# A change to a kernel

A Trainium2 kernel in Tile. Each change is traced through the code before it is run; then its result is given, and at the end why.

## The inputs

From the reference program:

~~~python
D_MODEL = 1024
BATCH = 1
SEQ = 256
DEPTH = 2
HEAD_DIM = 64
ROPE_DIM = HEAD_DIM // 4
ROPE_THETA = 500000.0
Q_BLOCK = 128
FOX_HEADS = D_MODEL // (2 * HEAD_DIM)
NSA_HEADS = D_MODEL // (2 * HEAD_DIM)
NSA_KV_GROUPS = 2
NSA_HPG = NSA_HEADS // NSA_KV_GROUPS
CMP_BLOCK = 32
CMP_STRIDE = 16
CMP_HIDDEN = 2 * HEAD_DIM
SLC_BLOCK = 64
SLC_TOPK = 16
WINDOW = 512
DIFF_HEADS = D_MODEL // (2 * HEAD_DIM)
MEM_TOKENS = 256
MEM_HEADS = 4
D_FF = 256 * math.ceil(8 * D_MODEL / 3 / 256)
N_EVEN = (DEPTH + 1) // 2
N_ODD = DEPTH // 2
RMS_EPS = 1e-6
FOX_W = FOX_HEADS * HEAD_DIM
NSA_W = NSA_HEADS * HEAD_DIM
NSA_KV_W = NSA_KV_GROUPS * HEAD_DIM
EVEN_SPLITS = (FOX_W, FOX_W, FOX_W, FOX_HEADS, NSA_W) + (NSA_KV_W,) * 6 + (3 * NSA_HEADS,)
EVEN_IN = sum(EVEN_SPLITS)
MIX_W = FOX_W + NSA_W
DIFF_QK_W = DIFF_HEADS * 2 * HEAD_DIM
DIFF_V_W = DIFF_HEADS * 2 * HEAD_DIM
ODD_IN = 2 * DIFF_QK_W + DIFF_V_W
MEM_W = MEM_HEADS * HEAD_DIM
GRID_W = 64
EPS = 1e-6
NA_HEADS = 8
def setup_inputs(seed=0):
    out = dict(first_inputs(seed))
    for name, value in second_inputs(seed + 1).items():
        if name != "x":
            out[name + "_2"] = value
    return out
def setup_inputs(seed=0):
    import zlib
    import numpy as np
    out = dict(_drawn_inputs(seed))
    spreads = {}
    factors = {'ev_cmp_pos_k': 8.0,
     'ev_cmp_pos_v': 3.152,
     'od_subln_g': 4.622,
     'ffn1_norm_2': 4.678,
     'na_q_norm_2': 8.0,
     'na_k_norm_2': 8.0,
     'na_rpb_2': 26.411,
     'gla_gf_bias_2': 55.808,
     'gla_gb_bias_2': 57.512,
     'gla_out_norm_2': 7.679,
     'mla_cq_norm_2': 8.0,
     'mla_ckv_norm_2': 6.295,
     'mla_q_norm_2': 8.0,
     'mla_k_norm_2': 8.0,
     'ffn2_norm_2': 4.799,
     'gla_gf_up_2': 8.0,
     'gla_gb_up_2': 8.0}
    for name, (base, spread) in spreads.items():
        noise = np.random.default_rng([zlib.crc32(name.encode()), seed]).standard_normal(out[name].shape)
        drawn = base * np.exp(spread * noise) if base else spread * noise
        out[name] = __import__('jax').numpy.asarray(drawn.astype(out[name].dtype))
    for name, factor in factors.items():
        out[name] = (out[name] * factor).astype(out[name].dtype)
    return out
~~~

## The kernel

This version passes the check below. Parts that the changes do not touch are left out, as marked.

~~~python
import functools
import itertools
import math
from contextlib import ExitStack, contextmanager
import numpy as np
import concourse.bass as bass
import concourse.tile as tile
from concourse import bacc, mybir
from concourse.bass_utils import run_bass_kernel_spmd
from concourse.masks import make_identity
F32 = mybir.dt.float32
F32R = mybir.dt.float32r
# ... lines 13 to 27 left out
HEAD, TAIL = 4, 6
AHEAD = 8
POINTS = "0123456789abc"
HOLD = {
    "even": "0115556666669abb",
    "odd": "346888899999aabb",
    "mix": "----------------",
    "mem0": "---125667889abcc",
# ... lines 36 to 42 stand in the diff
    out = []
    for n0 in range(0, N, nn):
        for k0 in range(0, K // 128, kk):
            for k in range(k0, k0 + kk, PIECE // nn):
# ... lines 47 to 62 left out
def pack_even(w, wo):
    c = np.cumsum([0, 512, 512, 512, 8, 512, 128, 128, 128, 128, 128, 128, 24])
    fq, fk, fv, fl, nq, kc, vc, ks, vs, kw, vw, gl = [w[:, c[i]:c[i + 1]] for i in range(12)]
# ... lines 66 to 81 left out
def pack_mix(w):
    c = np.cumsum([0, 512, 512, 512, 256, 256, 512, 512, 16, 16, 256, 256, 64, 3072])
    nq, nk, nv, gq, gk, gv, gr, gf, gb, cq, ckv, kr, gt = [w[:, c[i]:c[i + 1]] for i in range(13)]
# ... lines 85 to 87 left out
    return np.concatenate(out), np.concatenate([b for i in (0, 1, 2) for b in blocks(gt[:, i * D:(i + 1) * D], 8, 512)])
# ... lines 89 to 99 left out
def pack_rpb(rpb):
    tok = np.arange(256)
    r, c = tok // 64, tok % 64
    c0 = np.clip(c - 8, 0, 48)
    ok = (c[None, :] >= c0[:, None]) & (c[None, :] < c0[:, None] + 16)
    dr = np.broadcast_to(r[None, :] - r[:, None] + 7, (256, 256))
# ... lines 106 to 112 stand in the diff
    g["mem"] = a["mem"][0]
    g["pos"] = np.ascontiguousarray(a["positions"][0].reshape(2, 128).T)
    inv = (500000.0 ** (-np.arange(8) / 8.0)).astype(np.float32)
    g["inv"] = np.ascontiguousarray(np.broadcast_to(np.concatenate([inv, inv]), (128, 16)))
# ... lines 117 to 133 left out
    half = 32
# ... lines 135 to 138 left out
    for l in range(2):
# ... lines 140 to 145 left out
        cols = [np.concatenate([naq, naq]), np.concatenate([nak, nak]), a["gla_out_norm_2"][l]]
# ... lines 147 to 154 left out
        br = []
# ... lines 156 to 160 left out
class Net:
    def __init__(self, ctx, tc, ins, out):
        self.tc, self.nc, self.ins, self.out = tc, tc.nc, ins, out
        p = lambda name, bufs, **kw: ctx.enter_context(tc.tile_pool(name=name, bufs=bufs, **kw))
        self.const = p("const", 1)
        self.wraw = p("wraw", 4)
        self.slots = p("slots", 5)
        self.act = p("act", 2)
        self.small = p("small", 20)
        self.ps = p("ps", 4, space=PSUM)
# ... lines 171 to 190 left out
    def point(self, act, dve):
        self.points.append((act, dve))
    def hold_next(self, name, points):
        self.hold = [points[POINTS.index(c)] if c != "-" else () for c in HOLD[name]]
    def tile(self, shape, dt, tag, bufs=None):
        if tag == "half-":
            tag, bufs = "half", BUFS["half"][0]
        elif tag in BUFS:
            n = BUFS[tag]
            bufs = n[bool(self.side)]
            tag += self.side if tag not in ("P", "PT") else ""
        return self.act.tile(shape, dt, name=self.name(tag), tag=tag, bufs=bufs)
    def c(self, shape, name, dt=F32):
        n = math.prod(shape[1:]) * (2 if dt == BF else 4)
        self.const_bytes += -(-n // 32) * 32
        return self.const.tile(shape, dt, name=name)
    def sm(self, n=1):
        return self.small.tile([128, 16], F32, name=self.name("sm"), tag="sm" + self.side)[:, :n]
    def bank(self, tag):
# ... lines 210 to 227 stand in the diff
        n = k * 256
# ... lines 229 to 242 left out
        for _ in range(2):
# ... lines 244 to 258 left out
        self.identb = c([128, 128], "identb", BF)
# ... lines 260 to 265 left out
        cm = self.tile([128, 128], F32, "half")
        nc.gpsimd.memset(cm, 0.0)
        self.sel(cm, [[-1, 128]], 0, 1, NEG)
        self.causal = c([128, 128], "causal", BF)
        nc.vector.tensor_copy(self.causal, cm)
    def sel(self, dst, pat, base, mult, fill=0.0):
        self.nc.gpsimd.affine_select(dst, dst, pattern=pat, compare_op=ALU.is_ge, fill=fill, base=base,
                                     channel_multiplier=mult)
    def rows(self, dst, src, off=0, queue=None):
        n = dst.shape[-1]
        (queue or self.nc.gpsimd).dma_start(dst, bass.AP(tensor=src.tensor, offset=src.offset + off, ap=[[0, 128], [1, n]]))
    def gain(self, name, i, queue=None):
        g = self.u(i)
        self.rows(g, self.ins[name], queue=queue)
# ... lines 280 to 287 left out
        raw = self.wraw.tile([128, PIECE], F32, name=self.name("raw"), tag="raw")
        self.nc.sync.dma_start(raw[:, :n], bass.AP(tensor=src.tensor, offset=src.offset + off, ap=[[n, 128], [1, n]]))
        st[1] = off + 128 * n
# ... lines 291 to 294 left out
        for k0 in range(0, kk, per):
# ... lines 296 to 307 left out
    def split(self, hi, lo, src, scale=1.0):
# ... lines 309 to 316 left out
        mm = self.nc.tensor.matmul
        mm(out, a[0], b[0], start=first, stop=False)
        mm(out, a[0], b[1], start=False, stop=False)
        mm(out, a[1], b[0], start=False, stop=last)
    def mmx(self, out, w, k, first, last):
        mm = self.nc.tensor.matmul
# ... lines 323 to 327 left out
    def evac(self, dst, src, scale=1.0):
        self.flip ^= 1
        if self.flip or not isinstance(scale, float):
            a = self.nc.scalar.activation(dst, src, AF.Copy, scale=scale)
        elif scale == 1.0:
            a = self.nc.vector.tensor_copy(dst, src)
        else:
            a = self.nc.vector.tensor_scalar(dst, src, scale, None, op0=ALU.mult)
        self.last_evac = a.ins
    def rsq(self, parts, n=1):
# ... lines 338 to 347 left out
        junk = self.tile([128, 512], F32, "xn")
# ... lines 349 to 353 left out
        junk = self.tile([128, 512], F32, "xn")
# ... lines 355 to 357 left out
    def transposes(self, src, m):
        v = self.bank("t" if self.side else "u").rearrange("p (k n) -> p k n", k=4)
        for j in range(m):
            self.nc.tensor.transpose(v[:, j], src[:, j * 128:(j + 1) * 128], self.identf)
        return v[:, :m]
    def transpose_split(self, xT, src, t, k0, scale=1.0):
# ... lines 364 to 367 left out
    def prenorm(self, xT, t, g, src=None, later=False):
# ... lines 369 to 374 left out
            xn = self.tile([128, 512], F32, "xn")
# ... lines 376 to 388 left out
            yn = self.tile([128, 512], F32, "xn")
# ... lines 390 to 408 left out
    def projT(self, st, xT, evac):
        w = self.chunk(st, KT, 256)
        for c in range(2):
            ps = self.bank("a")[:, :256]
            for i in range(KT):
                self.mm3(ps, self.cut(w[i], c * 128, 128), (xT[0][:, i], xT[1][:, i]), i == 0, i == KT - 1)
            evac(c, ps)
# ... lines 416 to 431 left out
    def ffn(self, st, xT, finish):
# ... lines 433 to 437 left out
        tq = lambda t: slice(t * 128, (t + 1) * 128)
        hpair = lambda: [self.tile([128, 2, 256], F32R, n) for n in ("P", "PT")]
        def swiglu(g, u):
            sg, hh = (self.tile([128, 256], F32, "half") for _ in range(2))
# ... lines 442 to 445 left out
        def down(t, f, w, hT, hs=range(2)):
# ... lines 447 to 457 left out
                v = self.tile([128, 256], F32, "half")
# ... lines 459 to 466 left out
        hs = [hpair() for _ in range(HEAD // 2)]
# ... lines 468 to 489 left out
        hs = [hpair() for _ in range(TAIL // 2)]
# ... lines 491 to 498 left out
    def softmax(self, S, bias=None):
        nc = self.nc
        n, w = S.shape[1], S.shape[2]
        P = self.tile([128, 512], F32, "P")
        P = P[:, :n * w].rearrange("p (n w) -> p n w", n=n)
        if bias is not None:
            nc.sync.dma_start(P, bias)
        nm, su, r = self.sm(n), self.sm(n), self.sm(n)
        if bias is None:
            nc.vector.reduce_max(nm, S, axis=AX.X, negate=True)
            src = S
        else:
            m = self.sm(n)
            for i in range(n):
                nc.vector.tensor_tensor_reduce(P[:, i], S[:, i], P[:, i], 1.0, -3e38, ALU.add, ALU.max,
                                               m[:, i:i + 1])
            nc.vector.tensor_scalar(nm, m, -1.0, None, op0=ALU.mult)
            src = P
        for i in range(n):
            a = nc.scalar.activation(P[:, i], src[:, i], AF.Exp, bias=nm[:, i:i + 1], accum_out=su[:, i:i + 1])
        self.exp = a.ins
        nc.vector.reciprocal(r, su)
        return P, r
    def scaled(self, P, r):
        for i in range(P.shape[1]):
            d = self.nc.vector.tensor_scalar(P[:, i], P[:, i], r[:, i:i + 1], None, op0=ALU.mult)
        self.point(self.exp, d.ins)
    def probsT(self, P):
        m = P.shape[-1] // 128
        ps = self.transposes(P, m)
        PT = self.tile([128, 4, 128], F32, "PT")
        self.evac(PT[:, :m], ps)
        if self.points:
# ... lines 532 to 565 stand in the diff
        nc.sync.dma_start(pi, self.ins["pos"])
        nc.vector.tensor_copy(pf, pi)
        inv = c([128, 16], "inv")
        nc.sync.dma_start(inv, self.ins["inv"])
# ... lines 570 to 572 left out
        r1 = two - h1
# ... lines 574 to 576 left out
        for dst, shift in ((self.ss, 0.0), (self.cc, 0.25)):
# ... lines 578 to 593 left out
        a, b = (self.tile([128, 8, 16], F32, "half")[:, :nh] for _ in range(2))
# ... lines 595 to 600 left out
    def even_consts(self):
        nc, c = self.nc, self.c
        ps = self.tile([128, 4, 128], F32, "tok")
# ... lines 604 to 623 left out
        z = self.tile([128, 512], F32, "xn")
# ... lines 625 to 629 left out
        self.lfm = c([128, 2, 2, 8], "lfm")
# ... lines 631 to 633 left out
        for s in "kv":
            self.c2[s], self.cp[s] = c([128, 64], "c2" + s), c([128, 16], "cp" + s)
            nc.sync.dma_start(self.c2[s], self.ins["c2" + s])
            nc.sync.dma_start(self.cp[s], self.ins["cp" + s])
    def even(self, xT, finish, filler):
        nc = self.nc
        mm = nc.tensor.matmul
# ... lines 641 to 653 stand in the diff
            tk = self.tile([128, 512], F32, "tok")
            self.rope(hd(tk), hd(ps), t, 8)
            self.evac(qT2[:, :, t * 128:(t + 1) * 128], self.transposes(tk, 4), 0.125)
        self.proj(st, xT, KT, (512, evq))
        with self.chain():
            self.compress(kk, v5)
            fl, fa = (self.tile([128, 2, 8], F32, n, 1) for n in ("fl", "fa"))
            gt = self.tile([128, 2, 32], F32, "gt", 1)[:, :, :24]
            for t in range(2):
                nc.vector.tensor_add(fl[:, t], kk[t][:, 384:392], self.fb)
                nc.scalar.activation(gt[:, t], kk[t][:, 392:416], AF.Tanh, scale=0.5)
            nc.vector.tensor_scalar(gt, gt, 1.0, 0.5, op0=ALU.add, op1=ALU.mult)
            nc.scalar.activation(fa, fl, AF.Abs)
# ... lines 667 to 674 stand in the diff
                mm(cps[0:8, i, 128:256], self.lfm[:, 0, i], self.ones, start=True, stop=False)
                mm(cps[0:8, i, 128:256], self.lfm[:, 1, i], self.triu, start=False, stop=True)
            self.split(self.cE[0][0:8], self.cE[1][0:8], cps[0:8], -1.0)
            oT = self.pair(0, KT)
            for t in range(2):
                S = self.bank("s")[:, :128].rearrange("p (n w) -> p n w", w=16)
# ... lines 681 to 686 left out
                P = self.tile([128, 8, 16], F32, "half")
# ... lines 688 to 694 left out
                PcT = self.probsT(self.flat(P))
                O = self.bank("o").rearrange("p (k n) -> p k n", k=4)
                for u in self.causal_units():
# ... lines 698 to 711 stand in the diff
                            mm(o, self.vcbd[:, 2 * p + h], PcT[:, 0], start=True, stop=False)
# ... lines 713 to 725 stand in the diff
        def bias(o, p, w):
            for e in self.cE:
                mm(o, self.pairsel[:, p], e[:, :, :w], start=False, stop=False)
        with self.chain():
# ... lines 730 to 746 stand in the diff
        filler()
        self.projy(self.stream("ev_out"), oT, KT, finish)
    def compress(self, kk, v5):
        nc = self.nc
        mm = nc.tensor.matmul
        kd = self.q4(3)
        for t in range(2):
            dup = self.tile([128, 512], F32, "tok")
# ... lines 755 to 774 left out
        x, u = (self.tile([128, 256], F32, "half")[0:64] for _ in range(2))
# ... lines 776 to 779 left out
        nc.scalar.activation(u, u, AF.Tanh, scale=math.sqrt(2.0 / math.pi))
# ... lines 781 to 785 left out
        gv = self.tile([128, 4, 32], F32, "half")
# ... lines 787 to 800 left out
        lp = self.tile([128, 256], F32, "half")
        self.rows(lp, self.ins["lam"], queue=nc.sync)
        pr = self.tile([128, 2, 64], F32, "half")
# ... lines 804 to 810 left out
        self.lamc = c([128, 1], "lamc")
# ... lines 812 to 816 left out
    def odd(self, xT, finish, filler):
        nc = self.nc
        mm = nc.tensor.matmul
        self.mode("ring")
        st = self.stream("od_in")
# ... lines 822 to 824 left out
        def norm(O, t, half):
            of = O.rearrange("p k n -> p (k n)")
            r = self.rsq([self.ssqh(of, 4, 128)], 4)
            on = self.tile([128, 512], F32, "tok")
            nc.vector.tensor_mul(on.rearrange("p (k n) -> p k n", k=4), O,
# ... lines 830 to 841 stand in the diff
                self.evac(qT[:, :, t * 128:(t + 1) * 128], self.transposes(tk, 4), 0.125)
            V = self.v2(2 * half + 1)
# ... lines 844 to 864 stand in the diff
                        f()
# ... lines 866 to 872 stand in the diff
                        late.append(functools.partial(norm, O, t, half))
                        if half == 1 and i == 2:
                            late.pop()()
        filler()
        self.projy(self.stream("od_out"), oT, KT, finish)
# ... lines 878 to 887 stand in the diff
        ms = self.ins["mem"].rearrange("(t p) d -> t p d", t=2)
# ... lines 889 to 892 left out
        for t in range(2):
            self.prenorm(mT, 0, g, self.u(u[t]))
            ps = self.bank("a")
            for i in range(KT):
                self.mm3(ps, (mT[0][:, i], mT[1][:, i]), w[i], i == 0, i == KT - 1)
# ... lines 898 to 906 stand in the diff
        wq = self.chunk(self.stream(f"memq{l}"), KT, 256)
        self.gains()
        wo = self.chunk(self.stream(f"memo{l}"), 2, 1024)
# ... lines 910 to 916 stand in the diff
                self.evac(tk, ps, self.factor[t])
# ... lines 918 to 933 stand in the diff
                    for i in range(2):
                        self.mm3(y[n], (oT[0][:, i, tq(t)], oT[1][:, i, tq(t)]), self.cut(wo[i], n * 512, 512), i == 0,
                                 i == 1)
            self.point(*finish(t, y))
# ... lines 938 to 942 left out
        self.tri = c([128, 4, 128], "tri")
        nc.gpsimd.memset(self.tri, 1.0)
        for i, (step, base) in enumerate(((1, 0), (-1, -1), (-1, 0), (1, -1))):
# ... lines 946 to 956 left out
    def mix_loads(self, l):
        nc = self.nc
        self.cols = self.tile([128, 9], F32, "cols", 2)
# ... lines 960 to 963 left out
        rg = self.tile([128, 2, 64], F32, "rg", 1)
# ... lines 965 to 976 left out
    def na_qk(self, ps):
        nc = self.nc
        r = self.rsq([self.ssqh(ps, 8, 64)], 8)
        tk = self.tile([128, 512], F32, "tok")
        nc.vector.tensor_mul(tk.rearrange("p (h d) -> p h d", h=8), ps.rearrange("p (h d) -> p h d", h=8),
                             r[:, :, None].to_broadcast([128, 8, 64]))
        return self.transposes(tk, 4)
    def mix(self, l, xT, finish):
        nc = self.nc
        mm = nc.tensor.matmul
        self.mode("ring")
# ... lines 988 to 1006 stand in the diff
        def latent(t, ps, k0, c0):
            r = self.rsq([self.ssq(ps[:, :256], 256)])
            tk = self.tile([128, 256], F32, "half")
# ... lines 1010 to 1013 left out
        def ev1(t, ps):
            self.evac(kr[:, t], ps[:, 256:320])
            self.evac(gl[:, t], ps[:, 320:352])
            latent(t, ps, 0, 3)
# ... lines 1018 to 1024 stand in the diff
            def ev(n):
                def f(t, ps):
                    G[n, t] = self.tile([128, 512], F32, "tok")
# ... lines 1028 to 1043 left out
        steps, gla = self.gla_proj(st, xT, gl)
        y = [yna, None, None]
        todo = list(range(4))
        for c in MIX:
            if c == "M":
                with self.chain():
                    mla = self.mla_proj(l, cT, kr)
# ... lines 1051 to 1059 left out
            elif c == "b":
                self.proj(br, y[n // 2], 4, (512, branch(n // 2, G, n % 2, False)))
            else:
                steps[c]()
# ... lines 1064 to 1084 stand in the diff
    def rot(self, dst, x, i, t, n):
        nc = self.nc
        a = self.tile([128, 4, 64], F32, "half-")[:, :n]
# ... lines 1088 to 1094 left out
    def mla_proj(self, l, cT, kr):
        nc = self.nc
        mm = nc.tensor.matmul
        tq = lambda t: slice(t * 128, (t + 1) * 128)
        cols = self.cols
        cq = (cT[0][:, 0:2], cT[1][:, 0:2])
# ... lines 1101 to 1107 stand in the diff
        bc = lambda r, d: r[:, :, None].to_broadcast([128, 4, d])
        def nope(dst, t, ps, r, gcol):
            tk = self.tile([128, 512], F32, "tok")
# ... lines 1111 to 1116 left out
        for t in range(2):
            ps = self.bank("s")
            mul(ps, t, ckv, w, 0, 512)
            kk = self.sm(4)
            nc.vector.tensor_scalar(kk, self.ssqh(ps, 4, 192), self.ssq(kr[:, t], 192), None, op0=ALU.add)
            r = self.rsq([kk], 4)
            nope(knT, t, ps, r, cols[:, 8:9])
            kro = self.tile([128, 1, 64], F32, "kro", 2)
# ... lines 1125 to 1131 stand in the diff
        w = self.chunk(st, 2, 768)
        for t in range(2):
            ps, pr = self.bank("s"), self.bank("s")[:, :256]
# ... lines 1135 to 1137 left out
            nope(qnT, t, ps, r, cols[:, 7:8])
            qx = self.tile([128, 4, 64], F32, "half-")
            nc.vector.tensor_mul(qx, h4(pr), bc(r, 64))
# ... lines 1141 to 1166 stand in the diff
        nc = self.nc
# ... lines 1168 to 1174 stand in the diff
                nc.tensor.transpose(ps[0:32, 0:128], gl[:, t], self.identf)
                self.evac(self.gT[0:32, tq(t)], ps[0:32, 0:128])
            la = self.v2(4)
# ... lines 1178 to 1183 left out
            nc.scalar.activation(la, la, AF.Ln, bias=1.0)
            nc.vector.tensor_sub(ls, ls, la)
        def evqk(t, ps):
# ... lines 1187 to 1204 stand in the diff
        h42 = lambda a: a.rearrange("p (h e d) -> p h e d", h=4, e=2)
        dps = self.bank("u")[:, :16].rearrange("p (h c) -> p h c", h=4)
# ... lines 1207 to 1210 left out
        nc.scalar.activation(dec, dps, AF.Exp, scale=1.0 / 16.0)
        qeT = self.q4(4)
        S = self.u(0, 2).rearrange("p (h c v) -> p h c v", h=4, c=4)
# ... lines 1214 to 1216 left out
        def step(r, h, c, prev, u):
            nc.vector.scalar_tensor_tensor(S[r, h, c], S[r, h, prev], dec[r, h, prev:prev + 1], u, op0=ALU.mult,
                                           op1=ALU.add)
        for t in range(2):
# ... lines 1221 to 1225 left out
            for i in range(3):
                E = self.tile([128, 512], F32, "tok")
                nc.scalar.activation(E, eb if i == 2 else cb, AF.Exp, scale=-1.0 / 16.0 if i == 1 else 1.0 / 16.0)
                c = 0 if i == 0 else 256
                v = qk[:, t, c:c + 256].rearrange("p (h d) -> p h d", h=4)[:, :, None, :].to_broadcast([128, 4, 2, 64])
                nc.vector.tensor_mul(h42(E), h42(E), v)
# ... lines 1232 to 1271 stand in the diff
                for i in range(2):
                    o = O[i * 64:i * 64 + 64, h]
# ... lines 1274 to 1277 left out
            tk = self.tile([128, 512], F32, "tok")
# ... lines 1279 to 1283 left out
    def run(self, stages):
        nc = self.nc
# ... lines 1286 to 1293 stand in the diff
            nxt = {}
            def gains():
                v = {"even": 6, "odd": 6, "mem": 2}.get(kind, 0)
# ... lines 1297 to 1349 left out
for _l in range(2):
    STAGES += [("ffn", f"f1{_l}", f"f1n{_l}", 0.5), ("mix", _l, f"mn{_l}", 1.0), ("ffn", f"f2{_l}", f"f2n{_l}", 0.5)]
def build(tc, ins, out, stages=None):
# ... lines 1353 to 1359 stand in the diff
    with tile.TileContext(nc, schedule_with_timeline_sim=True) as tc:
        build(tc, ins, out)
    r = run_bass_kernel_spmd(nc, [arrays], core_ids=[0])
    return r.results[0]["out_0_dram"].reshape(1, 256, D)
~~~

## The check

Each version is built for the chip and then run in the instruction-level simulator with its race detector on. The run must end, and the outputs must be finite and agree with the reference within bounds. A version can fail by a data race, a semaphore race, a deadlock, NaN or inf, wrong values, a read of memory that it has not written, or a refusal by the build. The simulator fills memory that was never written with NaN and refuses most reads of bytes that still belong to an earlier tile. Tile gives a tile its slot at its first write; tiles of one tag take their slots in the order in which the code first writes them, while other ready work may be reordered; a deadlock over slots is found when the kernel is built. The race detector takes semaphore waits and drains, with what follows from them, as order. Queue order serves between TensorE's matmuls and transposes, except in the row-tile case below; on another engine it does not order a compute instruction's write after an earlier compute instruction's read, whatever the distance. It also counts as data races, when nothing orders them, two engines on one PSUM bank and 32-partition quadrant, reads included; two matmuls from different row tiles of one tiling mode into one bank and quadrant; and two Pool instructions in which different Q7 cores both read or both write the same 16 partitions, the cores being counted from each operand's start partition. A wait on an engine's compute instruction covers its earlier compute instructions. Most reads of SBUF or PSUM bytes last written under another tensor's name are refused, padding included.

## Change 1, to the kernel above

~~~diff
--- before.py
+++ after.py
@@ -36,7 +36,7 @@
     "mem1": "1235566779abbbcc",
 }
 MIX = "lqvrgBbgbMAgbgb"
-BUFS = {"tok": (3, 2), "half": (3, 2), "xn": (2, 1), "P": (3, 3), "PT": (3, 3)}
+BUFS = {"tok": (3, 2), "half": (3, 2), "xn": (2, 1), "P": (4, 4), "PT": (4, 4)}
 H8 = (0, 4, 1, 5, 2, 6, 3, 7)
 def blocks(w, kk, nn):
     K, N = w.shape
@@ -106,7 +106,7 @@
     dc = np.where(ok, c[None, :] - c[:, None] + 15, 31)
     padded = np.full((8, 15, 32), NEG, np.float32)
     padded[:, :, :31] = rpb
-    return np.ascontiguousarray(padded[:, dr, dc].reshape(4, 2, 2, 128, 256).transpose(0, 2, 3, 1, 4))
+    return np.ascontiguousarray(padded[:, dr, dc].reshape(2, 2, 2, 2, 128, 256).transpose(0, 3, 2, 4, 1, 5))
 def lay_out(a):
     g = {}
     g["x"] = a["x"][0]
@@ -210,18 +210,14 @@
         return self.ps.tile([128, 512], F32, name=self.name("ps_" + tag), tag=tag, bufs=1 if tag in "tu" else 2)
     def slot(self, tag, dt):
         return self.slots.tile([128, 2048], dt, name=self.name(tag), tag=tag, bufs=RING if tag == "ring" else SLOTS)
-    def begin(self, na, nr, nk=()):
+    def begin(self, na, nr):
         nc = self.nc
         self.A = [self.slot("slot", F32) for _ in range(na)]
         self.R = [self.slot("slot", F32R) for _ in range(nr)]
-        self.K = [self.slot("slot", F32).rearrange("p (a b n) -> p a b n", a=4, b=2) for _ in nk]
         for a in self.A:
             nc.gpsimd.memset(a[:, 0:1], 0.0)
         for r in self.R:
             nc.vector.tensor_copy(r[:, 0:1], self.zero)
-        for k, n in zip(self.K, nk):
-            nc.gpsimd.memset(k[0:64, :n, 1], 0.0)
-            nc.gpsimd.memset(k[64:128, :n, 0], 0.0)
     def u(self, i, n=1):
         return self.A[i // 2][:, i % 2 * 1024:(i % 2 + n) * 1024]
     def pair(self, i, k):
@@ -532,34 +528,46 @@
             act, dve = self.points[-1]
             self.point(*((self.last_evac, dve) if self.flip else (act, self.last_evac)))
         return PT
+    def probs(self, Ss, biases=(None, None)):
+        PTs = []
+        for S, bias in zip(Ss, biases):
+            P, r = self.softmax(S, bias)
+            self.scaled(P, r)
+            PTs.append(self.probsT(self.flat(P)))
+        return PTs
     def flat(self, P):
         return P.rearrange("p n w -> p (n w)")
     def q4(self, i):
         return self.u(i).rearrange("p (k n) -> p k n", k=4)
     def v2(self, i):
         return self.u(i).rearrange("p (t n) -> p t n", t=2)
-    def kpair(self, kb, k0, v, t):
-        m = v.shape[1]
-        s = slice(t * 128, t * 128 + v.shape[2])
-        for i in range(2):
-            h = slice(i * 64, (i + 1) * 64)
-            self.evac(kb[h, k0:k0 + m, i, s], v[h])
     def causal_units(self):
-        return [(0, 128, (0, 1)), (0, 128, (2, 3))] + [(1, 256, (p,)) for p in range(4)]
-    def score_unit(self, unit, qT, kb, extra=None, mask=True):
+        return [(0, 128, (0, 1, 2, 3)), (1, 256, (0, 1)), (1, 256, (2, 3))]
+    def score_unit(self, unit, qT, kT, extra=None, mask=True):
         mm = self.nc.tensor.matmul
         t, w, prs = unit
-        S = self.bank("s").rearrange("p (n w) -> p n w", w=w)
+        n = len(prs)
+        S = [self.bank("s")[:, :n * w].rearrange("p (n w) -> p n w", w=w) for _ in range(2)]
         q = slice(t * 128, (t + 1) * 128)
         for i, p in enumerate(prs):
-            o = S[:, 2 * i:2 * i + 2]
-            mm(o, qT[:, p, q], kb(p)[:, :, :w], start=True, stop=not mask)
+            for h in range(2):
+                r = slice(h * 64, h * 64 + 64)
+                mm(S[h][:, i], qT[r, p, q], kT(p)[r, :w], start=True, stop=not mask)
+        for h in range(2):
             if extra:
-                extra(o, p, w)
+                for i in range(0, n, 2):
+                    extra(S[h][:, i:i + 2], prs[i] + h, w)
             if mask:
-                mm(o[:, :, w - 128:], self.identb, self.causal[:, None, :].to_broadcast([128, 2, 128]), start=False,
+                mm(S[h][:, :, w - 128:], self.identb, self.causal[:, None, :].to_broadcast([128, n, 128]), start=False,
                    stop=True)
-        return S[:, :2 * len(prs)]
+        return S
+    def weigh(self, O, V, PTs, prs, nb, c0=0):
+        for i, p in enumerate(prs):
+            for h in range(2):
+                for b in range(nb):
+                    c = c0 + p * 128 + h * 64
+                    self.nc.tensor.matmul(O[h * 64:h * 64 + 64, p], V[:, b, c:c + 64], PTs[h][:, i * nb + b], start=b == 0,
+                                          stop=b == nb - 1)
     def rope_consts(self):
         nc, c = self.nc, self.c
         pi, pf = c([128, 2], "pos_i", I32), c([128, 2], "pos_f")
@@ -641,13 +649,13 @@
         self.mode("ring")
         st = self.stream("ev_in")
         hd = lambda a: a.rearrange("p (h d) -> p h d", d=64)
-        kb2, kb = self.K
+        kT, kT2 = self.q4(8), self.u(9)[:, :512].rearrange("p (b n) -> p b n", b=2)
         kk = [self.u(2)[:, t * 416:(t + 1) * 416] for t in range(2)]
         v5 = self.u(1)[:, :768].rearrange("p (t n) -> p t n", t=2)
         def evk(t, ps):
             self.rope(hd(kk[t][:, 0:384]), hd(ps[:, 0:384]), t, 6)
             self.evac(kk[t][:, 384:416], ps[:, 384:416])
-            self.kpair(kb2, 0, self.transposes(kk[t][:, 128:384], 2), t)
+            self.evac(kT2[:, :, t * 128:(t + 1) * 128], self.transposes(kk[t][:, 128:384], 2))
         self.proj(st, xT, KT, (416, evk), (384, lambda t, ps: self.evac(v5[:, t], ps)), tags="ao")
         qT2 = self.q4(0)
         def evq(t, ps):
@@ -667,8 +675,9 @@
             nc.scalar.activation(fa, fa, AF.Exp, scale=-1.0)
             nc.scalar.activation(fa, fa, AF.Ln, bias=1.0)
             nc.vector.tensor_scalar(fl, fl, 0.0, None, op0=ALU.min)
+            by = lambda a: a.rearrange("p t (a b c) -> p t a b c", a=2, b=2)
             for i in range(2):
-                nc.vector.tensor_sub(self.lfm[:, :, i, i::2], fl[:, :, i::2], fa[:, :, i::2])
+                nc.vector.tensor_sub(by(self.lfm[:, :, i])[:, :, :, :, i], by(fl)[:, :, :, i], by(fa)[:, :, :, i])
             cps = self.bank("t").rearrange("p (a b) -> p a b", a=2)
             for i in range(2):
                 mm(cps[0:8, i, 0:128], self.lfm[:, 0, i], self.triu, start=True, stop=True)
@@ -698,14 +707,15 @@
                     if u[0] != t:
                         continue
                     w, prs = u[1:]
-                    PTs = []
+                    PTs = [[], []]
                     for br in range(2):
-                        S = self.score_unit(u, qT2, lambda p: kb2[:, br])
-                        P, r = self.softmax(S)
-                        r2 = self.sm(r.shape[-1])
-                        nc.vector.tensor_mul(r2, r, gt[:, t, 8 + 8 * br + 2 * prs[0]:8 + 8 * br + 2 * prs[-1] + 2])
-                        self.scaled(P, r2)
-                        PTs.append(self.probsT(self.flat(P)))
+                        for h, S in enumerate(self.score_unit(u, qT2, lambda p: kT2[:, br])):
+                            P, r = self.softmax(S)
+                            r2 = self.sm(r.shape[-1])
+                            c = 8 + 8 * br + 2 * prs[0] + h
+                            nc.vector.tensor_mul(r2, r, gt[:, t, c:c + 2 * len(prs) - 1:2])
+                            self.scaled(P, r2)
+                            PTs[br].append(self.probsT(self.flat(P)))
                     for i, p in enumerate(prs):
                         for h in range(2):
                             o = O[h * 64:h * 64 + 64, p]
@@ -713,13 +723,13 @@
                             for br in range(2):
                                 for b in range(t + 1):
                                     c = 128 + br * 128 + h * 64
-                                    mm(o, v5[:, b, c:c + 64], PTs[br][:, (2 * i + h) * (t + 1) + b], start=False,
+                                    mm(o, v5[:, b, c:c + 64], PTs[br][h][:, i * (t + 1) + b], start=False,
                                        stop=br == 1 and b == t)
                 s = slice(t * 128, (t + 1) * 128)
                 self.split(oT[0][:, 4:8, s], oT[1][:, 4:8, s], O)
         qT, V = self.q4(2), self.v2(5)
         for j in range(2):
-            self.projT(st, xT, lambda c, ps: self.kpair(kb, 2 * j + c, ps[:, None, :], 0))
+            self.projT(st, xT, lambda c, ps: self.evac(kT[:, 2 * j + c], ps))
         for j in range(2):
             self.projT(st, xT, lambda c, ps: self.evac(qT[:, 2 * j + c], ps, 0.125))
         self.proj(st, xT, KT, (512, lambda t, ps: self.evac(V[:, t], ps)))
@@ -730,17 +740,10 @@
             O = None
             for u in self.causal_units():
                 t, w, prs = u
-                S = self.score_unit(u, qT, lambda p: kb[:, p], bias)
-                P, r = self.softmax(S)
-                self.scaled(P, r)
-                PT = self.probsT(self.flat(P))
+                PTs = self.probs(self.score_unit(u, qT, lambda p: kT[:, p], bias))
                 if prs[0] == 0:
                     O = self.bank("o").rearrange("p (k n) -> p k n", k=4)
-                for i, p in enumerate(prs):
-                    for h in range(2):
-                        for b in range(t + 1):
-                            mm(O[h * 64:h * 64 + 64, p], V[:, b, p * 128 + h * 64:p * 128 + h * 64 + 64],
-                               PT[:, (2 * i + h) * (t + 1) + b], start=b == 0, stop=b == t)
+                self.weigh(O, V, PTs, prs, t + 1)
                 if prs[-1] == 3:
                     s = slice(t * 128, (t + 1) * 128)
                     self.split(oT[0][:, 0:4, s], oT[1][:, 0:4, s], O)
@@ -830,12 +833,11 @@
                                  r[:, :, None].to_broadcast([128, 4, 128]))
             self.transpose_split(oT, on, t, 4 * half, self.subg)
         for half in range(2):
-            kb = self.K[half]
-            qT = self.q4(2 * half)
+            kT, qT = self.q4(8 + half), self.q4(2 * half)
             def evk(t, ps):
                 tk = self.tile([128, 512], F32, "tok")
                 self.rope(hd(tk), hd(ps), t, 8)
-                self.kpair(kb, 0, self.transposes(tk, 4), t)
+                self.evac(kT[:, :, t * 128:(t + 1) * 128], self.transposes(tk, 4))
             def evq(t, ps):
                 tk = self.tile([128, 512], F32, "tok")
                 self.rope(hd(tk), hd(ps), t, 8)
@@ -844,21 +846,21 @@
             self.proj(st, xT, KT, (512, evk), (512, evq), tags=("ao", "a")[half])
             self.proj(st, xT, KT, (512, lambda t, ps: self.evac(V[:, t], ps)))
             with self.chain():
-                units = self.causal_units()
-                for i, (ua, ub) in enumerate(zip(units[::2], units[1::2])):
-                    t = ua[0]
+                for i, u in enumerate(self.causal_units()):
+                    t, w, prs = u
+                    n = len(prs)
+                    S1, S2 = self.score_unit(u, qT, lambda p: kT[:, p])
+                    (P1, r1), (P2, r) = self.softmax(S1), self.softmax(S2)
+                    r2 = self.sm(n)
+                    nc.vector.tensor_scalar(r2, r, self.lamc, None, op0=ALU.mult)
                     Pd = self.tile([128, 4, 128], F32, "tok").rearrange("p a b -> p (a b)")
-                    for j, u in enumerate((ua, ub)):
-                        w, prs = u[1:]
-                        P, r = self.softmax(self.score_unit(u, qT, lambda p: kb[:, p]))
-                        r2 = self.sm(r.shape[-1])
-                        nc.vector.tensor_scalar(r2, r, self.lamc, None, op0=ALU.mult)
-                        for p in range(len(prs)):
-                            a, b = P[:, 2 * p], P[:, 2 * p + 1]
-                            d = Pd[:, j * 256 + p * w:j * 256 + (p + 1) * w]
-                            nc.vector.tensor_scalar(b, b, r2[:, 2 * p + 1:2 * p + 2], None, op0=ALU.mult)
-                            d = nc.vector.scalar_tensor_tensor(d, a, r[:, 2 * p:2 * p + 1], b, op0=ALU.mult,
-                                                               op1=ALU.subtract)
+                    for j in range(n):
+                        nc.vector.tensor_scalar(P2[:, j], P2[:, j], r2[:, j:j + 1], None, op0=ALU.mult)
+                        d = nc.vector.scalar_tensor_tensor(Pd[:, j * w:(j + 1) * w], P1[:, j], r1[:, j:j + 1], P2[:, j],
+                                                           op0=ALU.mult, op1=ALU.subtract)
+                        if j % 2:
+                            self.point(self.exp, d.ins)
+                    if n == 2:
                         self.point(self.exp, d.ins)
                     PT = self.probsT(Pd)
                     for f in late:
@@ -866,7 +868,7 @@
                     late = []
                     if i < 2:
                         O = self.bank("o").rearrange("p (k n) -> p k n", k=4)
-                    for j, p in enumerate(ua[2] + ub[2]):
+                    for j, p in enumerate(prs):
                         for b in range(t + 1):
                             mm(O[:, p], PT[:, j * (t + 1) + b], V[:, b, p * 128:(p + 1) * 128], start=b == 0, stop=b == t)
                     if i != 1:
@@ -878,10 +880,9 @@
     def mem_slots(self, l):
         nc = self.nc
         m = self.slot("slot", F32)
-        self.mkb[l] = m[:, :1024].rearrange("p (a b n) -> p a b n", a=2, b=2)
-        self.mV[l] = m[:, 1024:1536].rearrange("p (t n) -> p t n", t=2)
-        nc.gpsimd.memset(self.mkb[l][0:64, :, 1], 0.0)
-        nc.gpsimd.memset(self.mkb[l][64:128, :, 0], 0.0)
+        self.mkT[l] = m[:, :512].rearrange("p (a n) -> p a n", a=2)
+        self.mV[l] = m[:, 512:1024].rearrange("p (t n) -> p t n", t=2)
+        nc.gpsimd.memset(m[:, 0:1], 0.0)
     def mem_kv(self, l, u, r):
         nc = self.nc
         g = self.gain(f"mg{l}", u[2])
@@ -898,9 +899,8 @@
             tk = self.tile([128, 256], F32, "half")
             self.evac(tk, ps[:, :256])
             self.evac(self.mV[l][:, t], ps[:, 256:])
-            self.kpair(self.mkb[l], 0, self.transposes(tk, 2), t)
+            self.evac(self.mkT[l][:, :, t * 128:(t + 1) * 128], self.transposes(tk, 2))
     def mem(self, l, xT, finish):
-        mm = self.nc.tensor.matmul
         self.mode("ring")
         qT = self.u(0)[:, :512].rearrange("p (k n) -> p k n", k=2)
         oT = self.pair(0, 2)
@@ -910,7 +910,7 @@
         tq = lambda t: slice(t * 128, (t + 1) * 128)
         for t in range(2):
             with self.chain():
-                ps = self.bank("s")[:, :256]
+                ps = self.bank("ao"[t])[:, :256]
                 for i in range(KT):
                     self.mm3(ps, (xT[0][:, i, tq(t)], xT[1][:, i, tq(t)]), wq[i], i == 0, i == KT - 1)
                 tk = self.tile([128, 256], F32, "half")
@@ -918,16 +918,8 @@
                 q = self.nc.vector.tensor_scalar(qT[:, :, tq(t)], self.transposes(tk, 2), 0.125, None, op0=ALU.mult)
                 self.point(self.last_evac, q.ins)
                 O = self.bank("ao"[t])[:, :256].rearrange("p (k n) -> p k n", k=2)
-                for p in range(2):
-                    S = self.score_unit((t, 256, (p,)), qT, lambda p: self.mkb[l][:, p], mask=False)
-                    P, r = self.softmax(S)
-                    self.scaled(P, r)
-                    PT = self.probsT(self.flat(P))
-                    for h in range(2):
-                        for b in range(2):
-                            c = p * 128 + h * 64
-                            mm(O[h * 64:h * 64 + 64, p], self.mV[l][:, b, c:c + 64], PT[:, 2 * h + b], start=b == 0,
-                               stop=b == 1)
+                S = self.score_unit((t, 256, (0, 1)), qT, lambda p: self.mkT[l][:, p], mask=False)
+                self.weigh(O, self.mV[l], self.probs(S), (0, 1), 2)
                 self.point(*self.split(oT[0][:, 0:2, tq(t)], oT[1][:, 0:2, tq(t)], O))
                 y = [self.bank("ao"[t]) for _ in range(2)]
                 for n in range(2):
@@ -988,19 +980,16 @@
         st = self.stream(f"win{l}")
         tq = lambda t: slice(t * 128, (t + 1) * 128)
         cols = self.cols
-        kb = self.K[0]
+        kT = self.q4(8)
         qT, V = self.q4(0), self.v2(1)
         def evk(t, ps):
-            v = self.na_qk(ps)
-            for i in range(2):
-                h = slice(i * 64, (i + 1) * 64)
-                nc.scalar.activation(kb[h, :, i, tq(t)], v[h], AF.Copy, scale=cols[h, 1:2])
+            nc.scalar.activation(kT[:, :, tq(t)], self.na_qk(ps), AF.Copy, scale=cols[:, 1:2])
         def evq(t, ps):
             nc.scalar.activation(qT[:, :, tq(t)], self.na_qk(ps), AF.Copy, scale=cols[:, 0:1])
         self.proj(st, xT, KT, (512, evk), (512, evq), tags="ao")
         self.proj(st, xT, KT, (512, lambda t, ps: self.evac(V[:, t], ps)))
         with self.chain():
-            yna = self.na(l, qT, kb, V)
+            yna = self.na(l, qT, kT, V)
         cT = self.pair(2, 4)
         kr = self.u(5)[:, 512:640].rearrange("p (t n) -> p t n", t=2)
         gl = self.u(5)[:, 640:704].rearrange("p (t n) -> p t n", t=2)
@@ -1018,7 +1007,7 @@
         self.proj(st, xT, KT, (352, ev1))
         self.proj(st, xT, KT, (256, lambda t, ps: latent(t, ps, 2, 5)))
         gt, br = self.stream(f"wgt{l}"), self.stream(f"wbr{l}")
-        M = [self.v2(2), self.K[0][:, 2:4].rearrange("p a b n -> p (a b n)").rearrange("p (t n) -> p t n", t=2)]
+        M = [self.v2(2), self.v2(9)]
         mT = self.pair(0, KT)
         def gate(ns):
             G = {}
@@ -1064,21 +1053,14 @@
         G = gate((0, 1))
         self.proj(br, y[2], 4, *[(512, branch(2, G, n, True)) for n in range(2)], tags="as")
         self.projy(self.stream(f"wout{l}"), mT, KT, finish)
-    def na(self, l, qT, kb, V):
-        nc = self.nc
-        mm = nc.tensor.matmul
+    def na(self, l, qT, kT, V):
         yT = self.pair(0, 4)
         for t in range(2):
             O = self.bank("o").rearrange("p (k n) -> p k n", k=4)
-            for p in range(4):
-                S = self.score_unit((t, 256, (p,)), qT, lambda p: kb[:, p], mask=False)
-                P, r = self.softmax(S, self.ins[f"rpb{l}"][p, t])
-                self.scaled(P, r)
-                PT = self.probsT(self.flat(P))
-                for h in range(2):
-                    for b in range(2):
-                        c = p * 128 + h * 64
-                        mm(O[h * 64:h * 64 + 64, p], V[:, b, c:c + 64], PT[:, 2 * h + b], start=b == 0, stop=b == 1)
+            for i in range(2):
+                prs = (2 * i, 2 * i + 1)
+                S = self.score_unit((t, 256, prs), qT, lambda p: kT[:, p], mask=False)
+                self.weigh(O, V, self.probs(S, self.ins[f"rpb{l}"][i, t]), prs, 2)
             s = slice(t * 128, (t + 1) * 128)
             self.split(yT[0][:, :, s], yT[1][:, :, s], O)
         return yT
@@ -1101,7 +1083,7 @@
         ckv = (cT[0][:, 2:4], cT[1][:, 2:4])
         st = self.stream(f"mla{l}")
         knT, qnT = self.q4(1), self.q4(0)
-        kb = self.K[0]
+        krT = self.u(8)[:, :512].rearrange("p (k n) -> p k n", k=2)
         qrT = self.u(5)[:, :512].rearrange("p (k n) -> p k n", k=2)
         V = self.v2(6)
         h4 = lambda a: a.rearrange("p (h d) -> p h d", h=4)
@@ -1125,7 +1107,7 @@
             self.rot(kro, kr[:, t, None, :], 1, t, 1)
             krh = self.tile([128, 4, 64], F32, "half-")
             nc.vector.tensor_mul(krh, kro.to_broadcast([128, 4, 64]), bc(r, 64))
-            self.kpair(kb, 0, self.transposes(krh.rearrange("p h d -> p (h d)"), 2), t)
+            self.evac(krT[:, :, tq(t)], self.transposes(krh.rearrange("p h d -> p (h d)"), 2))
             pv = self.bank("s")
             mul(pv, t, ckv, w, 512, 512)
             self.evac(V[:, t], pv)
@@ -1141,26 +1123,25 @@
             qr = self.tile([128, 4, 64], F32, "half-")
             self.rot(qr, qx, 0, t, 4)
             self.evac(qrT[:, :, tq(t)], self.transposes(qr.rearrange("p h d -> p (h d)"), 2))
-        return qnT, qrT, knT, kb, V
-    def mla(self, qnT, qrT, knT, kb, V):
-        nc = self.nc
-        mm = nc.tensor.matmul
+        return qnT, qrT, knT, krT, V
+    def mla(self, qnT, qrT, knT, krT, V):
+        mm = self.nc.tensor.matmul
         tq = lambda t: slice(t * 128, (t + 1) * 128)
         yT = self.pair(2, 4)
         for t in range(2):
             O = self.bank("o").rearrange("p (k n) -> p k n", k=4)
-            for p in range(2):
-                S = self.bank("s").rearrange("p (n w) -> p n w", w=256)
-                for h in range(2):
-                    mm(S[:, h], qnT[:, 2 * p + h, tq(t)], knT[:, 2 * p + h], start=True, stop=False)
-                    mm(S[:, h], qrT[:, p, tq(t)], kb[:, p, h], start=False, stop=True)
-                P, r = self.softmax(S)
-                self.scaled(P, r)
-                PT = self.probsT(self.flat(P))
-                for h in range(2):
-                    for b in range(2):
-                        c = (2 * p + h) * 128
-                        mm(O[:, 2 * p + h], V[:, b, c:c + 128], PT[:, 2 * h + b], start=b == 0, stop=b == 1)
+            S = [self.bank("s").rearrange("p (n w) -> p n w", w=256) for _ in range(2)]
+            heads = [(p, h) for p in range(2) for h in range(2)]
+            for p, h in heads:
+                mm(S[h][:, p], qnT[:, 2 * p + h, tq(t)], knT[:, 2 * p + h], start=True, stop=False)
+            for p, h in heads:
+                r = slice(h * 64, h * 64 + 64)
+                mm(S[h][:, p], qrT[r, p, tq(t)], krT[r, p], start=False, stop=True)
+            PTs = self.probs(S)
+            for p, h in heads:
+                for b in range(2):
+                    c = (2 * p + h) * 128
+                    mm(O[:, 2 * p + h], V[:, b, c:c + 128], PTs[h][:, 2 * p + b], start=b == 0, stop=b == 1)
             self.split(yT[0][:, :, tq(t)], yT[1][:, :, tq(t)], O)
         return yT
     def gla_proj(self, st, xT, gl):
@@ -1168,7 +1149,7 @@
         mm = nc.tensor.matmul
         tq = lambda t: slice(t * 128, (t + 1) * 128)
         ls, qk, V, sr = self.v2(6), self.v2(2), self.v2(3), self.v2(7)
-        kb, vb = self.K[2], self.K[1]
+        keT = self.q4(10)
         def decays():
             for t in range(2):
                 ps = self.bank("u")
@@ -1187,18 +1168,14 @@
             nc.scalar.activation(qk[:, t, 0:256], ps[:, 0:256], AF.Copy, scale=0.125)
             nc.vector.tensor_copy(qk[:, t, 256:512], ps[:, 256:512])
         def evv(t, ps):
-            v = ps.rearrange("p (h d) -> p h d", h=4)
-            nc.scalar.activation(V[:, t], ps, AF.Copy)
-            for c in range(2):
-                h = slice(c * 64, c * 64 + 64)
-                nc.vector.tensor_copy(vb[h, :, c, tq(t)], v[h])
+            self.evac(V[:, t], ps)
         def evr(t, ps):
             th = self.tile([128, 512], F32, "tok")
             nc.scalar.activation(th, ps, AF.Tanh, scale=0.5)
             nc.vector.scalar_tensor_tensor(sr[:, t], th, 1.0, ps, op0=ALU.add, op1=ALU.mult)
         p = lambda f: lambda: self.proj(st, xT, KT, (512, f))
-        return {"l": decays, "q": p(evqk), "v": p(evv), "r": p(evr)}, (ls, qk, V, sr, kb, vb)
-    def gla(self, ls, qk, V, sr, kb, vb):
+        return {"l": decays, "q": p(evqk), "v": p(evv), "r": p(evr)}, (ls, qk, V, sr, keT)
+    def gla(self, ls, qk, V, sr, keT):
         nc = self.nc
         mm = nc.tensor.matmul
         tq = lambda t: slice(t * 128, (t + 1) * 128)
@@ -1232,40 +1209,40 @@
                 if i == 0:
                     self.evac(qeT[:, :, tq(t)], self.transposes(E, 4))
                 elif i == 1:
-                    self.kpair(kb, 0, self.transposes(E, 4), t)
+                    self.evac(keT[:, :, tq(t)], self.transposes(E, 4))
                 else:
-                    for g in range(2):
-                        U = self.bank("o").rearrange("p (h c v) -> p h c v", h=2, c=2)
-                        for j in range(2):
-                            h = 2 * g + j
-                            mm(U[:, j], E[:, h * 128:h * 128 + 128], vb[:, h, :, tq(t)], start=True, stop=True)
-                        hs = slice(2 * g, 2 * g + 2)
+                    U = [self.bank("o").rearrange("p (h v) -> p h v", h=4) for _ in range(2)]
+                    for h in range(4):
+                        hs = slice(h * 128, h * 128 + 128)
+                        for c in range(2):
+                            r = slice(c * 64, c * 64 + 64)
+                            mm(U[c][:, h], E[r, hs], V[r, t, hs], start=True, stop=True)
+                    if t == 0:
+                        nc.scalar.activation(S[b, :, 0], U[1][b], AF.Copy)
+                        nc.vector.tensor_copy(S[f, :, 1], U[0][f])
+                    else:
+                        nc.vector.tensor_copy(S[b, :, 2], U[1][b])
+                    for h in range(4):
                         if t == 0:
-                            nc.scalar.activation(S[b, hs, 0], U[b, :, 1], AF.Copy)
-                            nc.vector.tensor_copy(S[f, hs, 1], U[f, :, 0])
+                            step(f, h, 2, 1, U[1][f, h])
                         else:
-                            nc.vector.tensor_copy(S[b, hs, 2], U[b, :, 1])
-                        for j in range(2):
-                            h = 2 * g + j
-                            if t == 0:
-                                step(f, h, 2, 1, U[f, j, 1])
-                            else:
-                                step(f, h, 3, 2, U[f, j, 0])
-                                step(b, h, 1, 2, U[b, j, 0])
-                                step(b, h, 0, 1, S[b, h, 0])
+                            step(f, h, 3, 2, U[0][f, h])
+                            step(b, h, 1, 2, U[0][b, h])
+                            step(b, h, 0, 1, S[b, h, 0])
         yT = self.pair(1, 4)
         As = []
         for t in range(2):
             A = self.tile([128, 4, 128], F32, "PT")
             As.append(A)
-            for g in range(2):
-                ps = self.bank("s").rearrange("p (h e i) -> p h e i", h=2, e=2)
-                for i in range(2):
-                    for e in range(2):
-                        mm(ps[:, i, e], kb[:, 2 * g + i, e, tq(t)], qeT[:, 2 * g + i, tq(t)], start=True, stop=True)
-                tmp = self.tile([128, 512], F32, "tok").rearrange("p (h e i) -> p h e i", h=2, e=2)
-                nc.vector.tensor_mul(tmp, ps, self.tri[:, None, 0:2].to_broadcast([128, 2, 2, 128]))
-                nc.vector.tensor_add(A[:, 2 * g:2 * g + 2], tmp[:, :, 0], tmp[:, :, 1])
+            parts = [self.bank("s").rearrange("p (h i) -> p h i", h=4) for _ in range(2)]
+            for h in range(4):
+                for e in range(2):
+                    r = slice(e * 64, e * 64 + 64)
+                    mm(parts[e][:, h], keT[r, h, tq(t)], qeT[r, h, tq(t)], start=True, stop=True)
+            tmp = self.tile([128, 4, 128], F32, "tok")
+            for e, dst in enumerate((tmp, A)):
+                nc.vector.tensor_mul(dst, parts[e], self.tri[:, None, e].to_broadcast([128, 4, 128]))
+            nc.vector.tensor_add(A, A, tmp)
         for t, A in enumerate(As):
             O = self.bank("o").rearrange("p (h v) -> p h v", h=4)
             for h in range(4):
@@ -1286,8 +1263,8 @@
         self.early, self.factor = {}, {}
         first = ("ev_in", 832) if stages[0][0] == "even" else ("ffn0", 1024)
         self.load(stages[0][2], self.stream(first[0]), first[1])
-        self.mkb, self.mV = {}, {}
-        kinds = {"even": (4, 4, (2, 4)), "odd": (4, 3, (4, 4)), "mem": (2, 1), "mix": (4, 3, (4, 4, 4))}
+        self.mkT, self.mV = {}, {}
+        kinds = {"even": (5, 4), "odd": (5, 3), "mem": (2, 1), "mix": (6, 3)}
         names = [s[0] for s in stages]
         outs = self.out.rearrange("(t p) d -> t p d", t=2)
         for i, (kind, l, pre, post) in enumerate(stages):
@@ -1353,7 +1330,7 @@
     with ExitStack() as ctx:
         Net(ctx, tc, ins, out).run(stages or STAGES)
 def kernel(**inputs):
-    nc = bacc.Bacc("TRN2", target_bir_lowering=False, num_devices=1)
+    nc = bacc.Bacc("TRN2", target_bir_lowering=False, num_devices=1, dynamic_dma_scratch_size=8192)
     arrays = lay_out({k: np.asarray(v) for k, v in inputs.items()})
     ins = {k: nc.dram_tensor(k, v.shape, mybir.dt.from_np(v.dtype), kind="ExternalInput").ap() for k, v in arrays.items()}
     out = nc.dram_tensor("out_0_dram", (256, D), F32, kind="ExternalOutput").ap()
~~~

### Trace

1. The hunks in order.
   - `BUFS`: `P` and `PT` go from 3 to 4 slots, both modes.
   - `pack_rpb`: new head and block order.
   - `begin`: the zero-padded `K` slots go.
   - New `probs` and `weigh`; `kpair` goes; `causal_units` becomes 3 units; `score_unit` uses two "s" banks with K=64 row tiles.
   - `even`: keys in `q4(8)` and `u(9)`; `lfm` head order; four `PT` tiles per sliding/selected unit; fox through `probs`.
   - `odd`: two `P` tiles per unit.
   - `mem`: `mkT`, 512 columns; the query bank moves from "s" to "ao"[t].
   - `mix`, `na`, `mla`, `gla`: keys in `q4(8)`, `krT`, `keT`; row-tiled matmuls; `M[1]` is `v2(9)`.
   - `kinds`: even (5,4), odd (5,3), mix (6,3). DMA scratch is set to 8192.

2. Indices into `A`. `u(i)` reads `A[i // 2]`. Even and odd use `u(8)` and `u(9)`, which is A[4], and na=5. Mix uses `u(8)`, `u(9)` and `u(10)`, which are A[4] and A[5], and na=6. Slots per stage fall from 10 to 9 for even and mix, and from 9 to 8 for odd. All indices are in range.

3. Who writes the new key bytes? `kT2[:, :, t*128:...]` is written for t=0 and 1 on all 128 partitions. `projT` fills `kT[:, 2*j+c]` for 0 to 3. `keT` is evacuated for both t before the `parts` loop. `krT` and `mkT` are likewise filled in both halves. No zero half is needed now, since each matmul names only partitions `h*64:h*64+64`. This closes.

4. Do two row tiles share a bank? In `score_unit`, h=0 rows write S[0] and h=1 rows write S[1], and the two `self.bank("s")` calls give separate live tiles. The mask has K=128, another tiling mode. MLA sends the half `r` for h to `S[h]`; GLA sends c to `U[c]` and e to `parts[e]`. In every unit only one 64-row tile reaches each tensor. The output halves in `weigh` have K=128 and separate quadrants. No row-tile conflict appears.

5. Do groups interleave under `start`? In `score_unit` the score matmuls for i=0..n-1 all start in the same bank before `extra` and the mask accumulate. A start for column group i=1 clears the has-written bits of i=0. What then happens to the accumulate of the mask onto i=0? The Trainium skill's PSUM page says that a matmul without the first flag overwrites where the bit is clear, and that a first-flag matmul clears the whole bank for its quadrants.

6. Running it for unit (0,128,(0,1,2,3)), h=0: `mm(S[0][:, 0], ..., start=True, stop=not mask)` sets the bits of columns 0-127. The start for S[0][:, 1] clears the whole 2 KiB bank's bits and sets 128-255. The third sets only 256-383, and the fourth only 384-511. Then, for the sliding/selected branches, `mm(S[h][:, :, w - 128:], self.identb, ..., start=False, stop=True)` covers columns 0-511. Bits of 0-383 are clear, so the mask overwrites the scores there; only the last column group gets the sum. In the old code each pair had one start over both heads, followed by its own mask before the next start, so no group was open then. The new order opens n groups in one bank.

7. The same for w=256: n=2, the start of i=1 clears i=0. The mask covers columns 128-255 and 384-511, so S[h][:, 0, 128:256] becomes the pure mask (0 or NEG) while S[h][:, 0, 0:128] keeps its score. In fox, `extra` overwrites the i=0 scores with the first bias term. MLA does it too: `for p, h in heads` starts S[h][:, 0] and S[h][:, 1], then adds the rotary part, so p=0 holds only the rotary product. On a chip these values are finite, and they are wrong at the first even stage. The mask=False users (`mem`, `na`) stop at once and are unaffected.

8. Slot count of `PT` in even. `PcT = self.probsT(self.flat(P))` takes one `PT` slot and is read by `mm(o, self.vcbd[...], PcT[:, 0], start=True, ...)` in every unit of that t. The new loop then makes PTs[0][0], PTs[0][1], PTs[1][0] and PTs[1][1] before any of those matmuls. That is 1+4 = 5 live tiles on 4 slots. The old count was 1+2 = 3 on 3 slots.

9. Can a slot be freed before the fifth tile's first write? PTs[1][1] needs PcT, PTs[0][0], PTs[0][1] or PTs[1][0] released. At t=0 the last readers of all four are matmuls into O for pair 3. In issue order those follow the matmul of (i=0, h=1, br=1), which reads PTs[1][1]. All write one bank, where TensorE order has to be kept. At t=1 PcT is held longer still, up to the second unit. Only if later groups into O could be moved ahead of the blocked one would a slot come free. With order kept, the fifth write waits for a release that waits for it: a cycle seen at build.

10. Other live counts. `probs` holds two `PT`; odd holds P1 and P2 of four; GLA `As` holds two `PT`. In `mem`, tag "a" has 2 slots: ps, O, y0, y1, where `split` reads O before y1 is written. These close.

11. Head order. `lfm` position 4a+2b+i takes head 4a+2i+b, so `pairsel` index prs[i]+h gives heads 0,2 then 1,3, matching S[h]. The rpb transpose gives (i, t, h, q, pair, key), which matches `biases[h]`. Gates use `c:c + 2n - 1:2`, n entries. All agree.

12. Weighing. Two faults stand: open accumulation groups whose bits are cleared (steps 6 and 7), a fault met only when the kernel runs, and five live `PT` tiles on four slots (steps 8 and 9), met when the kernel is built. The slot cycle comes first. The forecast is a deadlock found at build; if matmuls were moved around it, the open groups would remain.

Verdict before the run: it deadlocks (chance of passing: 4 in 100).

### Result

The version deadlocked.

~~~text
DeadlockException: Deadlock detected!
Tile rg_2751_15904 (needed by I-15905, InstDMACopy from kernel.py::272) is waiting for a slot of tag 'rg' of pool 'act' (bufs=1); all of that tag's slots are held by rg_1714_9649.
Tile PT_149_833 (needed by I-834, InstActivation from kernel.py::327) is waiting for a slot of tag 'PT' of pool 'act' (bufs=4); all of that tag's slots are held by PT_116_716, PT_126_752, PT_133_775, PT_142_810.
Tile ps_t_155_881 (needed by I-882, InstMatmult from kernel.py::357) is waiting for a slot of tag 't' of pool 'ps' (bufs=1); all of that tag's slots are held by ps_t_148_828.
Tile P_192_1006 (needed by I-1011, InstActivation from kernel.py::514) is waiting for a slot of tag 'P' of pool 'act' (bufs=4); all of that tag's slots are held by P_160_894, P_167_913, P_176_940, P_183_959.
Tile ps_s_206_1044 (needed by I-1046, InstMatmult from kernel.py::555) is waiting for a slot of tag 's' of pool 'ps' (bufs=2); all of that tag's slots are held by ps_s_190_998, ps_s_191_999.
Tile raw_342_1821 (needed by I-1822, InstDMACopy from kernel.py::285) is waiting for a slot of tag 'raw' of pool 'wraw' (bufs=4); all of that tag's slots are held by raw_334_1793, raw_336_1800, raw_338_1807, raw_340_1814.
If the tiles on a line above must be live at the same time, raise bufs= for their tag or give some of them another tag.
  line 1337, in kernel: with tile.TileContext(nc, schedule_with_timeline_sim=True) as tc:
~~~

## Trying a fix

Steps 8 and 9 found it: `PT_149` is the fifth live `PT` tile; 116 is `PcT`, while 126, 133 and 142 are the first three of `PTs`. Count 4 must become 5. Steps 5 to 7 name open groups sharing a bank; each is now finished before the next start.

~~~diff
--- before.py
+++ after.py
@@ -37,5 +37,5 @@
 }
 MIX = "lqvrgBbgbMAgbgb"
-BUFS = {"tok": (3, 2), "half": (3, 2), "xn": (2, 1), "P": (4, 4), "PT": (4, 4)}
+BUFS = {"tok": (3, 2), "half": (3, 2), "xn": (2, 1), "P": (4, 4), "PT": (5, 5)}
 H8 = (0, 4, 1, 5, 2, 6, 3, 7)
 def blocks(w, kk, nn):
@@ -553,12 +553,10 @@
             for h in range(2):
                 r = slice(h * 64, h * 64 + 64)
-                mm(S[h][:, i], qT[r, p, q], kT(p)[r, :w], start=True, stop=not mask)
-        for h in range(2):
-            if extra:
-                for i in range(0, n, 2):
-                    extra(S[h][:, i:i + 2], prs[i] + h, w)
-            if mask:
-                mm(S[h][:, :, w - 128:], self.identb, self.causal[:, None, :].to_broadcast([128, n, 128]), start=False,
-                   stop=True)
+                o = S[h][:, i]
+                mm(o, qT[r, p, q], kT(p)[r, :w], start=True, stop=not mask)
+                if extra:
+                    extra(o, prs[i // 2 * 2] + h, i % 2, w)
+                if mask:
+                    mm(o[:, w - 128:], self.identb, self.causal, start=False, stop=True)
         return S
     def weigh(self, O, V, PTs, prs, nb, c0=0):
@@ -734,7 +732,7 @@
             self.projT(st, xT, lambda c, ps: self.evac(qT[:, 2 * j + c], ps, 0.125))
         self.proj(st, xT, KT, (512, lambda t, ps: self.evac(V[:, t], ps)))
-        def bias(o, p, w):
+        def bias(o, p, j, w):
             for e in self.cE:
-                mm(o, self.pairsel[:, p], e[:, :, :w], start=False, stop=False)
+                mm(o, self.pairsel[:, p], e[:, j, :w], start=False, stop=False)
         with self.chain():
             O = None
@@ -1134,7 +1132,6 @@
             heads = [(p, h) for p in range(2) for h in range(2)]
             for p, h in heads:
+                r = slice(h * 64, h * 64 + 64)
                 mm(S[h][:, p], qnT[:, 2 * p + h, tq(t)], knT[:, 2 * p + h], start=True, stop=False)
-            for p, h in heads:
-                r = slice(h * 64, h * 64 + 64)
                 mm(S[h][:, p], qrT[r, p, tq(t)], krT[r, p], start=False, stop=True)
             PTs = self.probs(S)
~~~

Five slots hold `PcT` and the four `PTs`, so the matmuls into `O` can run and release them. The slot adds 2 KiB per partition; the smaller DMA scratch likely leaves room for it. Finishing each score group before the next start keeps its sum, and `e[:, j, :w]` picks the same bias half as before. The remaining risk is a fault in the row-tiled stages that the deadlock hid. Chance of passing: 77 in 100.

The patched version passed the check.

The run confirms that five `PT` slots end the deadlock and fit; the patched version was not run on a chip. The patch cures that fault. "must" is too strong: the message also offers another tag. The score-order hunks were not tested alone, so the second fault stays unproven by a run. They give up the change's shared mask and bias matmuls, with twice as many for the bias, and the grouped starts in `mla`.

## Why change 1 failed

The deciding rule comes from the message and the check: a tile waits at its first write for a free slot of its tag, and tiles of one tag are first written in code order. A loop that holds all its tiles until its last one is read needs a slot for each. Before the change, one `PT` tile per branch covered both heads, so `PcT` and two branches fitted three slots.

On a chip. The build stops while the instructions are being ordered, so no program exists and nothing reaches a chip.

The trace in hindsight. The forecast was right. Steps 8 and 9 decided it. The doubt in step 9, whether later groups into `O` could be moved ahead of the blocked one, is settled: no slot came free.

The second fault, steps 5 to 7, was never run by itself, since the build stopped first. The patched version removes the condition for it: `score_unit` and `mla` finish each column group before the next start in that bank, so a start clears no bits that an open group still needs, by the rule of the Trainium skill's PSUM page. The live counts of step 10 are supported by the patched version, which leaves those counts alone and passes, though with a fifth `PT` slot.

To carry over. When a loop is changed to build more tiles of one tag before the last reads that release them, count every tile still live at the last first write, including one made before the loop, against `bufs` for that tag. When several column groups share a PSUM bank and 32-partition quadrant, check that no later `start=True` there falls between a group's start and its last accumulation.
